# A change to a kernel

A Trainium2 kernel in raw Bass. Each change is traced through the code before it is run; then its result is given, and at the end why.

## The inputs

From the reference program:

~~~python
D_MODEL = 1024
BATCH = 1
SEQ = 1024
DEPTH = 1
GRID_W = 64
CTX_LEN = 256
HGRN_HEADS = 4
HGRN_KEY = 128
HGRN_VAL = 128
HGRN_KDIM = HGRN_HEADS * HGRN_KEY
HGRN_WIDTH = HGRN_HEADS * HGRN_VAL
CONV_WIDTH = D_MODEL - HGRN_WIDTH
CONV_KERNEL = 31
CONV_PAD = CONV_KERNEL // 2
CHUNK = 64
D_FF = (((8 * D_MODEL + 2) // 3 + 255) // 256) * 256
N_MOD = 6
EPS = 1e-6
F_MIN = 1e-30
PROJ_SIZES = (HGRN_KDIM, HGRN_KDIM, HGRN_KDIM, HGRN_WIDTH, HGRN_WIDTH, CONV_WIDTH, CONV_WIDTH)
D_IN = sum(PROJ_SIZES)
kernel_name = "hybrid_hgrn2_conformer_dit_block"
_drawn_inputs = setup_inputs
def setup_inputs(seed: int = 0) -> dict:
    key = jax.random.key(seed)
    ks = jax.random.split(key, 24)
    f32 = jnp.float32
    nrm = lambda k, shape, s: jax.random.normal(k, shape, f32) * s
    gain = lambda k, shape: 1.0 + 0.05 * jax.random.normal(k, shape, f32)
    return {
        "x": nrm(ks[0], (BATCH, SEQ, D_MODEL), 1.0),
        "c": nrm(ks[1], (BATCH, D_MODEL), 1.0),
        "ctx": nrm(ks[2], (BATCH, CTX_LEN, D_MODEL), 1.0),
        "c_ctx": nrm(ks[3], (D_MODEL,), 1.0),
        "w_mod": nrm(ks[4], (DEPTH, D_MODEL, N_MOD * D_MODEL), 0.5 * D_MODEL ** -0.5),
        "b_mod": nrm(ks[5], (DEPTH, N_MOD * D_MODEL), 0.02),
        "pre_mix_g": gain(ks[6], (DEPTH, D_MODEL)),
        "post_mix_g": gain(ks[7], (DEPTH, D_MODEL)),
        "pre_ffn_g": gain(ks[8], (DEPTH, D_MODEL)),
        "post_ffn_g": gain(ks[9], (DEPTH, D_MODEL)),
        "w_in": nrm(ks[10], (DEPTH, D_MODEL, D_IN), D_MODEL ** -0.5),
        "w_out": nrm(ks[11], (DEPTH, D_MODEL, D_MODEL), D_MODEL ** -0.5),
        "hgrn_lb_fwd": nrm(ks[12], (DEPTH, HGRN_KDIM), 1.0),
        "hgrn_lb_bwd": nrm(ks[13], (DEPTH, HGRN_KDIM), 1.0),
        "hgrn_onorm_g": gain(ks[14], (DEPTH, HGRN_VAL)),
        "conv_dw_w": nrm(ks[15], (DEPTH, CONV_KERNEL, CONV_WIDTH), CONV_KERNEL ** -0.5),
        "conv_dw_b": nrm(ks[16], (DEPTH, CONV_WIDTH), 0.02),
        "conv_ln_g": gain(ks[17], (DEPTH, CONV_WIDTH)),
        "conv_ln_b": nrm(ks[18], (DEPTH, CONV_WIDTH), 0.02),
        "ffn_w_gate": nrm(ks[19], (DEPTH, D_MODEL, D_FF), D_MODEL ** -0.5),
        "ffn_w_up": nrm(ks[20], (DEPTH, D_MODEL, D_FF), D_MODEL ** -0.5),
        "ffn_w_down": nrm(ks[21], (DEPTH, D_FF, D_MODEL), D_FF ** -0.5),
    }
def setup_inputs(seed=0):
    import zlib
    import numpy as np
    out = dict(_drawn_inputs(seed))
    spreads = {}
    factors = {'ctx': 8.0,
     'c_ctx': 8.0,
     'post_mix_g': 3.716,
     'pre_ffn_g': 2.999,
     'post_ffn_g': 3.787,
     'hgrn_onorm_g': 5.134,
     'conv_dw_b': 7.192,
     'conv_ln_g': 4.607,
     'conv_ln_b': 21.7}
    for name, (base, spread) in spreads.items():
        noise = np.random.default_rng([zlib.crc32(name.encode()), seed]).standard_normal(out[name].shape)
        drawn = base * np.exp(spread * noise) if base else spread * noise
        out[name] = __import__('jax').numpy.asarray(drawn.astype(out[name].dtype))
    for name, factor in factors.items():
        out[name] = (out[name] * factor).astype(out[name].dtype)
    return out
~~~

## The kernel

This version passes the check below. Parts that the changes do not touch are left out, as marked.

~~~python
from contextlib import ExitStack
import numpy as np
import concourse.bass as bass
from concourse import mybir
F32 = mybir.dt.float32
F32R = mybir.dt.float32r
U8 = mybir.dt.uint8
ALU = mybir.AluOpType
ACT = mybir.ActivationFunctionType
P = 128
DM = 1024
KT = DM // P
SEQ = 1024
CTX = 256
TOK = CTX + SEQ
XT, CT = SEQ // P, CTX // P
NT = XT + CT
HEADS = 4
GRID = 64
ROWS = SEQ // GRID
TAPS = 31
PAD = TAPS // 2
DFF = 2816
FT = DFF // P
EPS = 1e-6
F_MIN = 1e-30
# ... lines 27 to 32 stand in the diff
TILES = [("b", 3072), ("a", 2560), ("ff", 512), ("fb", 1024), ("q", 0), ("g", 2048), ("v", 1536)]
# ... lines 34 to 39 stand in the diff
GRING = 3
GEMM_BY = ["dve" if k in ("g", "a") else "act" for _, k, _ in UNITS]
SCAN = 3
USES = [("level", l, hf) for l in range(LEVELS + 1) for hf in range(2)]
_scan = [[("turn", g, d) for d in range(2)] for g in range(SCAN)], [[("outer", g, d) for d in range(2)] for g in range(SCAN)]
# ... lines 45 to 51 left out
LRING, LBASE = 5, 3
# ... lines 53 to 60 left out
TURN_AT, OUTER_AT = 8, 9
OUT_AT = 12
PE_STEPS = [[] for _ in UNITS]
for _i, _u in enumerate(USES):
# ... lines 65 to 75 stand in the diff
TAIL = [("sum", 0), ("sum", 1), ("part", 4, 0), ("part", 4, 1), ("part", 5, 0), ("var",), ("part", 5, 1),
        ("rb", 0), ("rb", 1), ("part", 6, 0), ("part", 6, 1), ("part", 7, 0), ("part", 7, 1)]
TAIL += [("full", t, n) for t in range(4) for n in range(2)] + [("gate", 0), ("gate", 1)]
TAIL_BY = ["dve" if u[0] in ("sum", "rb") else "act" for u in TAIL]
TAIL_AT = [0, 0, 2, 2, 3, 3, 4, 4, 4, 5, 5, 6, 6, 7, 7, 8, 8, 9, 10, 10, 11, 12, 12]
TRING = 3
LAST_EARLY = TAIL.index(("full", 3, 1))
def taps_after(after, u):
    return range(sum(after[:u]), sum(after[:u + 1]))
N_GACT, N_GDVE = GEMM_BY.count("act"), GEMM_BY.count("dve")
# ... lines 86 to 88 left out
BODY_STEPS = 41
# ... lines 90 to 95 left out
    return max(u for u, (q, kind, _) in enumerate(UNITS) if q == p and kind != "vt")
def kernel_program(nc, x, ctx, w_mod, w_in, w_out, ffn_w_gate, ffn_w_up, ffn_w_down,
                   conv_dw_w, vectors, ident_in, masks_in, out):
    with ExitStack() as es:
        free = [(nc.sbuf_base + 31) // 32 * 32]
        spot = {}
        def sb(name, shape, dt=F32, offset=None):
            if offset is None:
                offset = free[0]
                free[0] += (int(np.prod(shape[1:])) * (1 if dt == U8 else 4) + 31) // 32 * 32
            spot[name] = offset
            return nc.alloc_sbuf_tensor_at(name, shape, dt, offset=offset)
        RAW = 3
# ... lines 109 to 113 left out
        RAW0 = free[0]
# ... lines 115 to 118 left out
        ident = sb("ident", [P, P])
        masks = sb("masks", [P, LEVELS, P], U8)
        vec = sb("vec", [P, NVEC])
        taps = sb("taps", [P, 4, TAPS])
        mod = sb("mod", [P, 6, KT, 2])
        gain = sb("gain", [P, KT, 2])
        gain2 = sb("gain2", [P, KT])
        gate = sb("gate", [P, 2, KT])
        silc = sb("silc", [P, KT, 32])
# ... lines 128 to 131 left out
        ones = sb("ones", [P, P])
        eps = sb("eps", [P, 1])
        ss = sb("ss", [P, 2, NT])
        rr = sb("rr", [P, 2, NT])
# ... lines 136 to 138 left out
        hT = sb("hT", [P, 2, KT, TOK], F32R)
        A0 = spot["hT"]
        cat = sb("cat", [P, 8, SEQ])
        W0 = free[0]
        F = sb("F", [P, 2, TOK])
        K = sb("K", [P, 2, TOK])
# ... lines 145 to 147 left out
        V = sb("V", [P, NT, P])
        AT = sb("AT", [P, SEQ])
        S = sb("S", [P, 2, XT, P])
        KC = sb("KC", [P, SEQ], offset=spot["S"])
        KTok = sb("KTok", [P, 2, 3, P])
        free[0] += 1024
# ... lines 154 to 168 stand in the diff
        sig_t = sb("sigt", [P, 8, DM], offset=A0)
        WO_AT = {0: A0 + 32768, 1: A0 + 40960, 2: A0 + 49152, 3: A0 + 49152, 4: A0 + 57344, 5: A0 + 65536,
                 6: A0 + 73728, 7: RAW0 + 20480}
        wo_t = [sb(f"wo{k}", [P, 2, DM], F32R, offset=WO_AT[k]) for k in range(KT)]
        wo_in = [sb(f"woin{k}", [P, 2, DM], offset=WO_AT[k]) for k in range(KT)]
        PART_AT = [spot["conv_u"]] + [RAW0 + 4096 * i for i in range(5)] + [W0, W0 + 4096]
        part = [sb(f"part{t}", [P, DM], offset=PART_AT[t]) for t in range(XT)]
# ... lines 176 to 194 left out
        def h2_block(t, q):
            sl = slice((t % 4) * P, (t % 4 + 1) * P)
# ... lines 197 to 211 left out
        bank = [es.enter_context(nc.psum_tensor(f"bank{i}", [P, BANK], F32)) for i in range(8)]
        x1_dram = nc.dram_tensor("x1_scratch", [SEQ, DM], F32, kind="Internal").ap()
        def sem(name):
            return es.enter_context(nc.semaphore(name))
        small_in = sem("small_in")
        x_in = [sem(f"x_in{i}") for i in range(NT)]
        mod_in = [sem(f"mod_in{i}") for i in range(KT)]
        raw_in = [sem(f"raw_in{i}") for i in range(RAW)]
        x1_in = [sem(f"x1_in{i}") for i in range(3)]
        x1_store = [sem(f"x1_store{i}") for i in range(3)]
        res_in = [sem(f"res_in{i}") for i in range(XT)]
        slot_in = [sem(f"slot_in{i}") for i in range(6)]
        wo_sem = [sem(f"wo_in{i}") for i in range(KT)]
        out_done = [sem(f"out_done{i}") for i in range(XT)]
        pe_cols, cols_done, sil_sig, lb_exp = sem("pe_cols"), sem("cols_done"), sem("sil_sig"), sem("lb_exp")
# ... lines 227 to 234 stand in the diff
        k_ready, kc_ready, q_ready = sem("k_ready"), sem("kc_ready"), sem("q_ready")
        state_done, sq_ready, rs_ready, conv_done = sem("state_done"), sem("sq_ready"), sem("rs_ready"), sem("conv_done")
        tail_full, tail_act, tail_dve = sem("tail_full"), sem("tail_act"), sem("tail_dve")
        ln_centred, ln_square, ln_sum = sem("ln_centred"), sem("ln_square"), sem("ln_sum")
        ln_root, ln_rstd, ln_normed, ln_sig, ln_out = (sem("ln_root"), sem("ln_rstd"), sem("ln_normed"),
                                                       sem("ln_sig"), sem("ln_out"))
        cat_hi, cat_lo, o_hi, o_lo = sem("cat_hi"), sem("cat_lo"), sem("o_hi"), sem("o_lo")
        last_hi, last_lo, mix_sum = sem("last_hi"), sem("last_lo"), sem("mix_sum")
        g_full, g_done = sem("g_full"), sem("g_done")
        mix_full, mix_root, mix_done, x1_root = sem("mix_full"), sem("mix_root"), sem("mix_done"), sem("x1_root")
        h2_used = sem("h2_used")
        x2_ready, h2_full, h2_free, h2_hi, h2_lo = (sem("x2_ready"), sem("h2_full"), sem("h2_free"),
# ... lines 247 to 265 left out
        def first(s):
            return isinstance(s, int) and s == 0
        def cat_tile(i):
            return cat[:, bass.ds(i, 1), :].rearrange("p o n -> p (o n)")
        def tap_views(h, n):
            k = n + (n >= PAD)
            t0, t1 = max(0, PAD - k), GRID - max(0, k - PAD)
            out = cat_tile(h + 4).rearrange("p (r c) -> p r c", c=GRID)[:, :, t0:t1]
            src = conv_u[:].rearrange("p (r c) -> p r c", c=GRID)[:, :, t0 + k - PAD:t1 + k - PAD]
# ... lines 275 to 281 left out
        wm = w_mod.rearrange("l (k p) (m n) -> (l m) k p n", p=P, m=6)
        win = w_in.rearrange("l (k p) n -> (l p) k n", p=P)
        wo = w_out.rearrange("l (k p) n -> (l k) p n", p=P)
        wg = ffn_w_gate.rearrange("l (k p) n -> (l p) k n", p=P)
# ... lines 286 to 292 stand in the diff
        def head_fill(s, p):
            mine = SLOT_TILES[SLOT[p]]
            return s * len(mine) + (mine.index(p) + 1)
        def ffn_rounds(eng, body):
            body(0, 0)
            body(1, 1)
            with eng.Fori(0, (NGROUP - 3) // 2) as r:
                body(r * 2 + 2, 0)
                body(r * 2 + 3, 1)
            body(NGROUP - 1, (NGROUP - 1) % 2)
        def gu_no(n, j):
            return j if first(n) else n * 6 + (j - 2)
        def down_no(n, j):
# ... lines 306 to 311 stand in the diff
            sp.dma_start(vrow[0:NVEC, :], vectors).then_inc(small_in, 16)
            sp.dma_start(trow[0:TAPS, :], conv_dw_w.rearrange("l t n -> (l t) n")).then_inc(small_in, 16)
            sp.dma_start(ident[:], ident_in).then_inc(small_in, 16)
            sp.dma_start(mask32[:], masks_in).then_inc(small_in, 16)
            def load_x(t):
                n = TORD[t]
                sp.dma_start(xst[:, t, :], cf[n] if n < CT else xf[n - CT]).then_inc(x_in[t], 16)
            def load_mod(n):
                for k in range(KT):
                    if n:
                        sp.wait_ge(mod_full, (n - 1) * KT + k + 1)
                    sp.dma_start(mraw[:, k, :], wm[MODS[n], k]).then_inc(mod_in[k], 16)
            def load_chunk(c):
                if c < NCH:
                    sp.wait_ge(mod_full, 2 * KT)
                else:
                    sp.wait_ge(mod_used, c - NCH + 1)
                sp.dma_start(mraw[:, CHUNK_AT[c % NCH], :], wm[MODS[2 + c // KT], c % KT]).then_inc(chunk_in[c % NCH], 16)
            def load_tile(s, p):
                col = (s - 1) * P + (P + TILES[p][1])
                mine = SLOT_TILES[SLOT[p]]
                k = mine.index(p)
                if k:
                    sp.wait_ge(gemm_full, s * NUNIT + (last_unit(mine[k - 1]) + 1))
                elif not first(s):
# ... lines 337 to 358 stand in the diff
            def load_ffn(i, n, kind):
                row = n * 2 + int(kind[1])
                at = row if kind[0] == "d" else row * P
                at = at if isinstance(at, int) else sp.snap(at)
                if kind[0] == "d":
                    sp.dma_start(slot_raw[i][:, 1, :].rearrange("p (o n) -> p o n", o=1),
                                 wd[bass.ds(at, 1)].rearrange("o p n -> p o n")).then_inc(slot_in[i], 16)
                else:
                    w = wg if kind[0] == "g" else wu
                    sp.dma_start(slot_raw[i][:, 1, :].rearrange("p (k n) -> p k n", k=KT),
                                 w[:, :, bass.ds(at, P)]).then_inc(slot_in[i], 16)
# ... lines 370 to 417 left out
        def _(pe):
            def mm(o, l, r, start, stop):
                return pe.matmul(o, l, r, start=start, stop=stop, skip_group_check=True)
# ... lines 421 to 430 left out
            def mod_step(n, k):
                b0, bt = LBASE + 2 * n, 7
                if k < KT:
                    pe.wait_ge(mod_in[k], 16 * (n + 1))
                    for q in range(2):
                        g = 32 * (2 * (k % 2) + q)
                        ins = mm(bank[b0][g:g + 32, :], silc[:, k, :], mraw[:, k, q * BANK:(q + 1) * BANK],
                                 k < 2, k >= KT - 2)
                    ins.then_inc(mod_full, 1)
                else:
                    pe.wait_ge(mod_row, n + 1)
                    if n:
                        pe.wait_ge(mod_done, n)
                    for j in range(KT):
# ... lines 445 to 475 stand in the diff
                    pe.wait_ge(w_lo, s * NTILE + (p + 1))
# ... lines 477 to 482 stand in the diff
                    for t in range(min(4, NT - 4 * n)):
                        ins = pe.transpose(b[:, t * P:(t + 1) * P], vT[:, n % 2, t * P:(t + 1) * P], ident[:])
                else:
# ... lines 486 to 491 stand in the diff
            def use(h, i):
                kind, a1, a2 = USES[i]
                b = bank[LBASE + i % LRING]
                wait_bank(USE_BY, LRING, i, h, use_act, use_dve)
# ... lines 496 to 527 left out
                elif kind == "o":
# ... lines 529 to 532 left out
                    for cc in range(4):
                        ch = a1 * 4 + cc
                        o = b[:, cc * P:(cc + 1) * P]
                        sl = slice(ch * P, (ch + 1) * P)
# ... lines 537 to 539 left out
                elif kind == "ssq":
                    pe.wait_ge(sq_ready, h * 2 + 2)
                    for ch in range(XT):
                        ins = mm(b[:, ch:ch + 1], AT[:, ch * P:(ch + 1) * P], ones[:, 0:1], True, True)
                else:
                    if a1 == 0:
                        pe.wait_ge(rs_ready, h + 1)
                    for cc in range(4):
# ... lines 548 to 573 stand in the diff
                u = TAIL[i]
                b = bank[i % TRING]
                if i >= TRING:
                    who = TAIL_BY[i - TRING]
                    pe.wait_ge(tail_act if who == "act" else tail_dve, ordinal(TAIL_BY, i - TRING) + 1)
                if u[0] == "sum":
                    if u[1] == 0:
                        pe.wait_ge(conv_done, HEADS)
# ... lines 582 to 713 left out
        def _(act):
# ... lines 715 to 721 left out
            def x_rms(t):
                act.wait_ge(x_in[t], 16)
                if step.n:
                    step.wait()
                step(act.activation(junk[:], xst[:, t, :], ACT.Square, accum_out=ss[:, 0, t:t + 1]))
                step.wait()
                act.activation(ss[:, 1, t:t + 1], ss[:, 0, t:t + 1], ACT.Sqrt, bias=eps[:], scale=1.0 / DM).then_inc(x_root, 1)
            def mod_rows(n):
                act.wait_ge(mod_full, KT * (n + 1))
                act.activation(mrow[:, n % 2, :], bank[LBASE + 2 * n][:], ACT.Copy).then_inc(mod_row, 1)
            act.sem_inc(gemm_act, N_GACT)
            act.sem_inc(use_act, N_UACT)
# ... lines 734 to 749 stand in the diff
                    return
                act.wait_ge(gemm_full, s * NUNIT + (u + 1))
                b = bank[u % GRING]
                sl = slice(n * BANK, (n + 1) * BANK)
                if kind in ("ff", "fb"):
# ... lines 755 to 757 left out
                    act.activation(F[:, 0 if kind == "ff" else 1, n * BANK:n * BANK + w], b[:, 0:w],
                                   ACT.Sigmoid).then_inc(gemm_act, 1)
                elif kind == "q":
                    act.activation(qraw[:, sl], b[:], ACT.Copy, scale=float(P) ** -0.5).then_inc(gemm_act, 1)
# ... lines 762 to 800 left out
            def act_body(s, gemm, rec, more):
                for u in range(NUNIT):
                    p, _, n = UNITS[u]
# ... lines 804 to 808 left out
                    if u == last_unit(NTILE - 2) + 2 and more:
                        head_hi(s + 1, 0)
                    if n == 0 and 1 <= p < NTILE - 1 and p != NTILE - 2:
                        head_hi(s, p + 1)
                    if rec:
                        for i in PE_STEPS[u]:
                            act_use(s - 1, i)
# ... lines 816 to 824 stand in the diff
                act.wait_ge(wo_sem[k], 16)
                act.activation(wo_t[k][:, 0], wo_in[k][:, 1], ACT.Copy).then_inc(o_hi, 1)
            def cat_parts(k, hf=None):
                sl = slice(0, SEQ) if hf is None else slice(hf * BANK, (hf + 1) * BANK)
                act.activation(cat_hi_t[:, k, sl], cat[:, k, sl], ACT.Copy).then_inc(cat_hi if k != 3 else last_hi, 1)
            def squares(hf):
                for j in range(4):
                    sl = slice(hf * BANK, (hf + 1) * BANK)
                    act.wait_ge(ln_centred, 4 * hf + j + 1)
                    act.activation(sig_t[:, 4 + j, sl], cat[:, 4 + j, sl], ACT.Square).then_inc(ln_square, 1)
            def ln_roots():
                i = TAIL.index(("var",))
                act.wait_ge(tail_full, i + 1)
                act.activation(lss[:, 0, :], bank[i % TRING][:, 0:XT], ACT.Sqrt, bias=eps[:],
                               scale=1.0 / BANK).then_inc(tail_act, 1)
            def swish_sig(hf):
                for j in range(4):
                    sl = slice(hf * BANK, (hf + 1) * BANK)
# ... lines 843 to 913 left out
            def mix_root_(t):
# ... lines 915 to 917 left out
                act.activation(rr[:, 1, t:t + 1], ss[:, 1, t:t + 1], ACT.Sqrt, bias=eps[:],
                               scale=1.0 / DM).then_inc(mix_root, 1)
            def x1_root_(t):
# ... lines 921 to 923 left out
                act.activation(rr[:, 0, t:t + 1], ss[:, 0, t:t + 1], ACT.Sqrt, bias=eps[:],
                               scale=1.0 / DM).then_inc(x1_root, 1)
            def h2_part(t):
# ... lines 927 to 929 left out
                for k in range(4, KT):
                    step(act.activation(h2f[:, k, :], bank[7][:, (k - 4) * P:(k - 3) * P], ACT.Identity,
                                        scale=gain2[:, k:k + 1], bias=mod[:, 3, k, 0:1]))
# ... lines 933 to 943 left out
            def act_pair(n, pair, par):
# ... lines 945 to 950 left out
                for p in range(2):
                    pos = 2 * pair + p
                    fi, hf, _ = gu_at(n, pos)
# ... lines 954 to 983 left out
            for t in range(XT):
# ... lines 985 to 988 left out
                act.activation(rr[:, 0, t:t + 1], ss[:, 0, t:t + 1], ACT.Sqrt, bias=eps[:],
                               scale=1.0 / DM).then_inc(y_root, 1)
        @block.gpsimd
        def _(pool):
            def lo_part(lo, full, hi):
                return pool.tensor_tensor(lo, full, hi.bitcast(F32), ALU.subtract)
# ... lines 995 to 1006 stand in the diff
                for p in range(NTILE):
                    head_lo(s, p)
            def wo_lo(i):
                k = WO_ORDER[i]
                pool.wait_ge(o_hi, i + 1)
                lo_part(wo_t[k][:, 1], wo_in[k][:, 1], wo_t[k][:, 0]).then_inc(o_lo, 1)
            def cat_low(i):
                k, hf = (i, None) if i < len(EARLY) else CAT_ORDER[i - len(EARLY)]
                sl = slice(0, SEQ) if hf is None else slice(hf * BANK, (hf + 1) * BANK)
                pool.wait_ge(cat_hi, i + 1)
                lo_part(cat_lo_t[:, k, sl], cat[:, k, sl], cat_hi_t[:, k, sl]).then_inc(cat_lo, 1)
# ... lines 1018 to 1045 left out
        def _(dve):
# ... lines 1047 to 1063 left out
            dve.tensor_tensor(silc[:, :, 0:2].rearrange("p k a -> p a k"), silt[:],
                              vec[:, 0:2 * KT].rearrange("p (a k) -> p a k", a=2), ALU.mult).then_inc(cols_done, 1)
# ... lines 1066 to 1070 left out
            step(dve.tensor_tensor(lb[:, 0, :], lbt[:, 0, :], lbt[:, 0, :], ALU.subtract))
            step.wait()
            step(dve.tensor_scalar(lb[:, 1, :], lb[:, 0, :], -1.0, 1.0, ALU.mult, ALU.add))
            step(dve.tensor_scalar(lb[:, 2, :], lb[:, 0, :], 1.0, -1.0, ALU.mult, ALU.add))
            def norm_x(t):
# ... lines 1076 to 1082 stand in the diff
                if n < 2:
                    c0 = n * 2 * KT
# ... lines 1085 to 1131 stand in the diff
                sl = slice(n * BANK, (n + 1) * BANK)
                if kind == "g":
                    dve.wait_ge(g_sig, s * 2 + (n + 1))
                    dve.tensor_tensor(cat_tile(s)[:, sl], b[:], cat_tile(s)[:, sl], ALU.mult).then_inc(gemm_dve, 1)
                elif kind == "a":
                    dve.wait_ge(gemm_full, s * NUNIT + (u + 1))
                    dve.wait_ge(gemm_act, s * N_GACT + (N_GACT + n + 1))
                    c = cat_tile(s + 4)[:, sl]
                    dve.tensor_tensor(conv_u[:, sl], b[:], c, ALU.mult).then_inc(gemm_dve, 1)
            def conv_start(h):
                dve.wait_ge(gemm_dve, h * N_GDVE + N_GDVE + 2)
                c = cat_tile(h + 4)
                bias = vec[:, bass.ds(h + R_DWB, 1)]
                conv_last[0] = step(dve.tensor_scalar(c, conv_u[:], tap_weight(h, PAD), bias, ALU.mult, ALU.add))
            def conv_tap(h, n):
                out, src, w = tap_views(h, n)
# ... lines 1148 to 1169 left out
            def rec_level(h, l, part):
                bs = 1 << (l - 1)
                half = TOK // 2
# ... lines 1173 to 1207 left out
            def rec_states(h, g):
                for d in range(2):
                    i = USES.index(("outer", g, d))
                    dve.wait_ge(use_full, h * NUSE + (i + 1))
                    for j in range(3):
                        n = 3 * g + j
                        src = bank[LBASE + i % LRING][:, j * P:(j + 1) * P]
# ... lines 1215 to 1230 left out
            def rec_out(h, u):
# ... lines 1232 to 1242 left out
                elif u == OUT_AT + 2:
                    for hf in range(2):
# ... lines 1245 to 1248 left out
                        dve.tensor_tensor(c, bank[LBASE + i % LRING][:], c, ALU.mult).then_inc(use_dve, 1)
            def rec_step(h, u, part):
# ... lines 1251 to 1255 left out
                elif level:
                    rec_level(h, level, part)
                elif part == 0:
                    pass
                elif OUTER_AT <= u < OUTER_AT + SCAN:
# ... lines 1261 to 1267 stand in the diff
                        rec_step(s - 1, u, 0)
                    if UNITS[u][1:] == ("a", 1):
                        conv_start(s)
                    for n in taps_after(taps, u):
# ... lines 1272 to 1290 stand in the diff
                for j in range(4):
                    c = cat[:, 4 + j, hf * BANK:(hf + 1) * BANK]
                    ins = dve.scalar_tensor_tensor(c, bank[i % TRING][:], -1.0 / BANK, c, ALU.mult, ALU.add)
                    ins.then_inc(ln_centred, 1)
                dve.wait_ge(ln_centred, 4 * hf + 4)
                dve.sem_inc(tail_dve, 1)
            def sum_squares():
# ... lines 1298 to 1300 left out
                dve.tensor_tensor(sig_t[:, 4], sig_t[:, 4], sig_t[:, 5], ALU.add).then_inc(ln_sum, 1)
# ... lines 1302 to 1304 left out
            def normed(hf):
                i = TAIL.index(("rb", hf))
                dve.wait_ge(tail_full, i + 1)
                for j in range(4):
                    c = cat[:, 4 + j, hf * BANK:(hf + 1) * BANK]
                    dve.tensor_tensor(c, bank[i % TRING][:], c, ALU.mult).then_inc(ln_normed, 1)
                dve.wait_ge(ln_normed, 4 * hf + 4)
                dve.sem_inc(tail_dve, 1)
            def swish(hf):
                for j in range(4):
                    sl = slice(hf * BANK, (hf + 1) * BANK)
                    dve.wait_ge(ln_sig, 4 * hf + j + 1)
                    dve.tensor_tensor(cat[:, 4 + j, sl], cat[:, 4 + j, sl], sig_t[:, 4 + j, sl], ALU.mult).then_inc(ln_out, 1)
# ... lines 1318 to 1324 stand in the diff
                    sum_squares()
                elif u == 3:
                    rstds()
                elif u == 4 or u == 5:
                    normed(u - 4)
                elif u == 6 or u == 7:
                    swish(u - 6)
            for hf in range(2):
                sl = slice(hf * BANK, (hf + 1) * BANK)
                dve.wait_ge(last_hi, hf + 1)
                dve.tensor_tensor(cat_lo_t[:, 3, sl], cat[:, 3, sl], cat_hi_t[:, 3, sl].bitcast(F32),
                                  ALU.subtract).then_inc(last_lo, 1)
            def mix_add(t):
                if t == 0:
                    dve.wait_ge(tail_act, TAIL_BY.count("act"))
                for n in range(2):
                    sl = slice(n * BANK, (n + 1) * BANK)
# ... lines 1342 to 1378 left out
            def dve_pair(n, pair, par):
# ... lines 1380 to 1390 left out
                for p in range(2):
                    pos = 2 * pair + p
                    fi, hf, _ = gu_at(n, pos)
# ... lines 1394 to 1396 left out
                    sl = slice(hf * BANK, (hf + 1) * BANK)
                    dve.tensor_tensor(mid[:, par, fi, 1, sl], mid32[:, p, :], mid[:, par, fi, 0, sl].bitcast(F32),
                                      ALU.subtract).then_inc(mid_lo, 1)
            def dve_down(n, t, banks=4, halves=(0, 1)):
                for hf in halves:
                    i = 2 * t + hf
                    b = bank[(4 + i) % 8] if banks == 8 else bank[4 + i % 4]
                    sl = slice(hf * BANK, (hf + 1) * BANK)
# ... lines 1405 to 1464 left out
~~~

## The check

Each version is built for the chip and then run in the instruction-level simulator with its race detector on. The run must end, and the outputs must be finite and agree with the reference within bounds. A version can fail by a data race, a semaphore race, a deadlock, NaN or inf, wrong values, a read of memory that it has not written, or a refusal by the build. The simulator fills memory that was never written with NaN and refuses most reads of bytes that still belong to an earlier tile.

## Change 1, to the kernel above

~~~diff
--- before.py
+++ after.py
@@ -27,6 +27,8 @@
 BANK = 512
 LEVELS = 7
 TORD = list(range(CT, NT)) + list(range(CT))
+GROUPS = [range(0, 4), range(4, 8), range(8, 10)]
+XBANK = [0, 1, 2, 4, 6, 3, 5, 7] + [3 + r % 5 for r in range(16)]
 R_C, R_CC, R_BM, R_PREM, R_PREF, R_POSTM, R_POSTF, R_LBF, R_LBB, R_DWB, R_LNG, R_LNB, R_ON = (
     0, 8, 16, 64, 72, 80, 88, 96, 100, 104, 108, 112, 116)
 NVEC = 117
@@ -34,6 +36,7 @@
 NTILE = len(TILES)
 UNITS = [(p, kind, n) for p, (kind, _) in enumerate(TILES)
          for n in range(3 if kind in ("ff", "fb", "v") else 2)]
+UNITS[1], UNITS[2] = UNITS[2], UNITS[1]
 UNITS.insert(-1, (NTILE - 1, "vt", 0))
 UNITS += [(NTILE - 1, "vt", 1), (NTILE - 1, "vt", 2)]
 NUNIT = len(UNITS)
@@ -65,11 +68,12 @@
     _at = {"level": LEVEL_AT[_u[1] % 8], "turn": TURN_AT + _u[1], "outer": OUTER_AT + _u[1], "o": OUT_AT,
            "ssq": OUT_AT + 1, "rb": OUT_AT + 2}[_u[0]]
     PE_STEPS[_at].append(_i)
-CHUNKS_AFTER = [4, 4, 4, 4, 4, 4, 4, 4]
-TAPS_FIRST = [0, 0, 0, 0, 0, 0, 0, 0, 3, 3, 3, 3, 3, 3, 2, 2, 2, 2, 2, 2]
+CHUNKS_FIRST = [0, 2, 2, 2, 2, 2, 2, 2, 2]
+CHUNK_LATE = [3, 5, 7, 9, 11, 13, 15, 17]
+TAPS_FIRST = [0, 0, 0, 1, 1, 1, 1, 1, 1, 3, 3, 3, 3, 2, 2, 2, 2, 2, 2, 0]
 TAPS_AFTER = [0, 0, 0, 0, 1, 1, 1, 1, 3, 2, 4, 4, 3, 3, 3, 3, 0, 1, 0, 0]
 assert sum(TAPS_FIRST) == sum(TAPS_AFTER) == TAPS - 1
-assert sum(CHUNKS_AFTER) == 4 * KT
+assert sum(CHUNKS_FIRST) == 2 * KT and len(CHUNK_LATE) == KT
 WO_ORDER = [0, 1, 2, 4, 5, 6, 7, 3]
 CAT_ORDER = [(k, hf) for hf in range(2) for k in range(4, 8)]
 EARLY = [0, 1, 2]
@@ -154,15 +158,16 @@
         conv_u = sb("conv_u", [P, SEQ])
         assert free[0] <= nc.sbuf_usable_end, (free[0], nc.sbuf_usable_end)
         xst = sb("xst", [P, NT, DM], offset=W0)
-        xfull = sb("xfull", [P, 2, KT, P], offset=W0 + 40960)
+        xfull = sb("xfull", [P, 4, BANK], offset=W0 + 40960)
         vrow = sb("vrow", [P, P], offset=W0 + 49152)
         trow = sb("trow", [P, 4 * P], offset=W0 + 49152 + 512)
         junk = sb("junk", [P, DM], offset=W0 + 49152 + 2560)
         mask32 = sb("mask32", [P, LEVELS, P], offset=W0 + 49152 + 2560 + 4096)
         mraw = sb("mraw", [P, KT, DM], offset=spot["cat"])
         mrow = sb("mrow", [P, 2, BANK], offset=A0 + 32768)
-        macc = sb("macc", [P, 4, DM], offset=spot["K"])
+        macc = sb("macc", [P, DM], offset=spot["K"])
         vT = sb("vT", [P, 2, BANK], offset=RAW0 + RAW * 2 * DM * 4)
+        diag = sb("diag", [P, 8, P], offset=RAW0 + RAW * 2 * DM * 4)
         arena = sb("arena", [P, 28 * DM], offset=A0)
         cat_hi_t = sb("cathi", [P, 8, DM], F32R, offset=A0)
         cat_lo_t = sb("catlo", [P, 8, DM], F32R, offset=spot["cat"])
@@ -227,8 +232,9 @@
         mod_full, mod_row, mod_turned, mod_done = (sem("mod_full"), sem("mod_row"), sem("mod_turned"),
                                                    sem("mod_done"))
         chunk_in, mod_used = [sem(f"chunk_in{i}") for i in range(6)], sem("mod_used")
-        x_root, xn_ready, xp_full, xp_free = sem("x_root"), sem("xn_ready"), sem("xp_full"), sem("xp_free")
-        h_hi, h_lo = sem("h_hi"), sem("h_lo")
+        x_root, xn_ready, xp_full = sem("x_root"), sem("xn_ready"), sem("xp_full")
+        x_hi, x_full = sem("x_hi"), sem("x_full")
+        lo_dve, lo_pool, late_in = sem("lo_dve"), sem("lo_pool"), sem("late_in")
         w_hi, w_lo = sem("w_hi"), sem("w_lo")
         gemm_full, gemm_act, gemm_dve, g_sig = sem("gemm_full"), sem("gemm_act"), sem("gemm_dve"), sem("g_sig")
         use_full, use_act, use_dve = sem("use_full"), sem("use_act"), sem("use_dve")
@@ -286,7 +292,7 @@
         wu = ffn_w_up.rearrange("l (k p) n -> (l p) k n", p=P)
         wd = ffn_w_down.rearrange("l (k p) n -> (l k) p n", p=P)
         MODS = [1, 0, 2, 3, 4, 5]
-        CHUNK_AT = [1, 2, 3, 5, 6, 7]
+        CHUNK_AT = [1, 2, 5, 6, 7]
         NCH = len(CHUNK_AT)
         SLOT = [0, 1, 2, 0, 1, 2, 1]
         SLOT_TILES = [[p for p in range(NTILE) if SLOT[p] == r] for r in range(RAW)]
@@ -306,6 +312,12 @@
             if last(n):
                 return 6 * NGROUP - 2 + j
             return n * 6 + (8 + j)
+        def x_part(i):
+            g, k = i // KT, i % KT
+            t0, n = TORD[GROUPS[g][0]] * P, len(GROUPS[g]) * P
+            a = 1 if g == 2 else 0
+            return (slice(t0, t0 + n), bank[XBANK[i]][:, 0:n], xfull[:, i % 4, 0:n],
+                    gain[:, k, a:a + 1], mod[:, 0, k, a:a + 1])
         block = es.enter_context(nc.Block())
         @block.sync
         def _(sp):
@@ -337,22 +349,42 @@
                     sp.wait_ge(gemm_full, s * NUNIT + (last_unit(mine[-1]) + 1 - NUNIT))
                 sp.dma_start(ring_in[SLOT[p]][:, 1, :].rearrange("p (k n) -> p k n", k=KT),
                              win[:, :, bass.ds(col, P)]).then_inc(raw_in[SLOT[p]], 16)
+            def load_late(s, k):
+                sp.wait_ge(mod_used, s * KT + (KT + k))
+                sp.dma_start(mraw[:, 7, :].rearrange("p (o n) -> p o n", o=1),
+                             wm[bass.ds(sp.snap(s + 3), 1), k].rearrange("o p n -> p o n")).then_inc(late_in, 16)
             load_mod(0)
-            for t in range(2):
+            for t in range(4):
                 load_x(t)
-                load_tile(0, t)
+            load_tile(0, 0)
             load_mod(1)
-            for t in range(2, NT):
+            load_tile(0, 1)
+            for t in range(4, NT):
                 load_x(t)
             load_tile(0, 2)
-            for c in range(4 * KT):
-                if c in (12, 18, 24):
-                    load_tile(0, c // 6 + 1)
+            for c in range(2 * KT):
+                if c in (10, 12):
+                    load_tile(0, c // 2 - 2)
                 load_chunk(c)
+            load_tile(0, 5)
+            load_tile(1, 0)
             load_tile(0, 6)
-            with sp.Fori(1, HEADS) as s:
-                for p in range(NTILE):
-                    load_tile(s, p)
+            with sp.Fori(1, HEADS - 1) as s:
+                load_tile(s, 1)
+                load_tile(s, 2)
+                load_late(s, 0)
+                load_tile(s, 3)
+                load_tile(s, 4)
+                load_late(s, 1)
+                load_tile(s, 5)
+                for k in range(2, 5):
+                    load_late(s, k)
+                load_tile(s, 6)
+                load_tile(s + 1, 0)
+                for k in range(5, KT):
+                    load_late(s, k)
+            for p in range(1, NTILE):
+                load_tile(HEADS - 1, p)
             sp.wait_ge(gemm_full, HEADS * NUNIT)
             for k in WO_ORDER[:-1]:
                 sp.dma_start(wo_in[k][:, 1, :], wo[k]).then_inc(wo_sem[k], 16)
@@ -445,31 +477,38 @@
                         c0 = n * 2 * KT + 2 * j
                         ins = mm(bank[bt][:, c0:c0 + 2], mrow[:, n % 2, (j % 4) * P:(j % 4 + 1) * P], sel[:, j // 4, :], True, True)
                     ins.then_inc(mod_turned, 1)
-            def mod_sum(n):
-                pe.wait_ge(mod_used, (n - 1) * KT)
+            def mod_sum(s, src, out):
+                pe.wait_ge(mod_used, s * KT + 2 * KT)
                 for j in range(KT):
-                    ins = mm(bank[LBASE + n - 2][:, j:j + 1], macc[:, n - 2, j * P:(j + 1) * P], ones[:, 0:1], True, True)
+                    ins = mm(out[:, j:j + 1], src[:, j * P:(j + 1) * P], ones[:, 0:1], True, True)
                 ins.then_inc(mod_turned, 1)
+            def turn_x(i):
+                g, k = i // KT, i % KT
+                if k == 0:
+                    pe.wait_ge(xn_ready, GROUPS[g][-1] + 1)
+                if i == 5:
+                    pe.wait_ge(mod_done, 2)
+                earlier = [j for j in range(i) if XBANK[j] == XBANK[i]]
+                if earlier:
+                    pe.wait_ge(x_hi, earlier[-1] + 1)
+                    pe.wait_ge(x_full, earlier[-1] + 1)
+                for c, t in enumerate(GROUPS[g]):
+                    ins = mm(bank[XBANK[i]][:, c * P:(c + 1) * P], xst[:, t, k * P:(k + 1) * P], diag[:, t % 8, :],
+                             True, True)
+                ins.then_inc(xp_full, 1)
             pe.wait_ge(cols_done, 2)
-            for n in range(2):
-                for k in range(KT + 1):
-                    mod_step(n, k)
-            def turn_x(t):
-                pe.wait_ge(xn_ready, t + 1)
-                for half in range(2):
-                    n = 2 * t + half
-                    if n >= 4:
-                        pe.wait_ge(xp_free, n - 3)
-                    for k in range(4):
-                        kk = half * 4 + k
-                        ins = pe.transpose(bank[LBASE + n % 4][:, k * P:(k + 1) * P], xst[:, t, kk * P:(kk + 1) * P],
-                                           ident[:])
-                    ins.then_inc(xp_full, 1)
+            for k in range(KT + 1):
+                mod_step(0, k)
+            for k in range(KT + 1):
+                mod_step(1, k)
+                if k == 3:
+                    for i in range(5):
+                        turn_x(i)
             def wait_bank(by, ring, i, s, act_sem, dve_sem):
                 who, k, ago = ring_wait(by, ring, i)
                 n = by.count(who)
                 pe.wait_ge(act_sem if who == "act" else dve_sem, s * n + ((1 - ago) * n + k + 1))
-            def project(s, u):
+            def project(s, u, row=True):
                 p, kind, n = UNITS[u]
                 b = bank[u % GRING]
                 if n == 0 and kind != "vt":
@@ -477,6 +516,8 @@
                 wait_bank(GEMM_BY, GRING, u, s, gemm_act, gemm_dve)
                 def w(k):
                     return [ring[SLOT[p]][:, q, k * P:(k + 1) * P] for q in range(2)]
+                if u == NUNIT - 1 and row:
+                    mod_sum(s, cat[:, 3], b[:, 2 * P:])
                 if kind == "vt":
                     v = UNITS.index((p, "v", n))
                     pe.wait_ge(gemm_act, s * N_GACT + (N_GACT + ordinal(GEMM_BY, v) + 1))
@@ -486,6 +527,9 @@
                     t0 = n * BANK if kind in ("ff", "fb", "v") else CTX + n * BANK
                     wd_ = min(BANK, TOK - t0)
                     for k in range(KT):
+                        if first(s) and u in (0, 2, 4):
+                            i = u // 2 * KT + k
+                            pe.wait_ge(lo_pool if i % 2 else lo_dve, i // 2 + 1)
                         ins = product(b[:, 0:wd_], w(k), [hT[:, q, k, t0:t0 + wd_] for q in range(2)],
                                       k == 0, k == KT - 1)
                 ins.then_inc(gemm_full, 1)
@@ -548,26 +592,27 @@
                         ins = mm(b[:, cc * P:(cc + 1) * P], view(hss, XT + a1 * 4 + cc, [(0, P)]), ident[:],
                                  True, True)
                 ins.then_inc(use_full, 1)
-            for t in range(7):
-                turn_x(t)
-            pe.wait_ge(h_lo, 4)
+            for i in range(5, KT):
+                turn_x(i)
             project(0, 0)
-            for t in range(7, NT):
-                turn_x(t)
-            for u in range(1, NUNIT):
-                if u == 1 or u == 4:
-                    pe.wait_ge(h_lo, 8 if u == 1 else NT)
+            project(0, 1)
+            for i in range(KT, 3 * KT):
+                turn_x(i)
+            for u in range(2, NUNIT):
                 project(0, u)
-            pe.wait_ge(xp_free, 2 * NT)
-            pe.wait_ge(mod_done, 2)
-            for n in range(2, 6):
-                mod_sum(n)
-            pe.wait_ge(mod_done, 6)
-            with pe.Fori(1, HEADS) as s:
+                if u == 13:
+                    mod_sum(-1, macc[:], bank[LBASE])
+            def pe_step(s, row):
                 for u in range(NUNIT):
-                    project(s, u)
+                    if u == (NUNIT - 1) % GRING:
+                        pe.wait_ge(mod_done, s + 3)
+                    project(s, u, row)
                     for i in PE_STEPS[u]:
                         use(s - 1, i)
+            pe.wait_ge(mod_done, 3)
+            with pe.Fori(1, HEADS - 1) as s:
+                pe_step(s, True)
+            pe_step(HEADS - 1, False)
             pe.wait_ge(gemm_act, (HEADS + 1) * N_GACT)
             pe.wait_ge(gemm_dve, (HEADS + 1) * N_GDVE)
             def tail(i):
@@ -734,16 +779,28 @@
             def head_hi(s, p):
                 act.wait_ge(raw_in[SLOT[p]], head_fill(s, p) * 16)
                 act.activation(ring[SLOT[p]][:, 0], ring_in[SLOT[p]][:, 1], ACT.Copy).then_inc(w_hi, 1)
+            def part_hi(i):
+                sl, src, _, scale, shift = x_part(i)
+                act.wait_ge(mod_done, 2)
+                act.wait_ge(xp_full, i + 1)
+                act.activation(hT[:, 0, i % KT, sl], src, ACT.Identity, scale=scale, bias=shift).then_inc(x_hi, 1)
             mod_rows(0)
-            for t in range(2):
+            for t in range(4):
                 x_rms(t)
-                head_hi(0, t)
+            head_hi(0, 0)
             mod_rows(1)
-            for t in range(NT):
-                if t + 2 < NT:
-                    x_rms(t + 2)
-                act.wait_ge(xp_free, 2 * t + 2)
-                act.activation(hT[:, 0, :, TORD[t] * P:(TORD[t] + 1) * P], xfull[:, t % 2], ACT.Copy).then_inc(h_hi, 1)
+            for i in range(KT):
+                part_hi(i)
+            for t in range(4, 8):
+                if t == 5:
+                    head_hi(0, 1)
+                x_rms(t)
+            for i in range(KT, 2 * KT):
+                part_hi(i)
+                if i % KT in (3, 5):
+                    x_rms(7 + i % KT // 2)
+            for i in range(2 * KT, 3 * KT):
+                part_hi(i)
             def evac(s, u):
                 p, kind, n = UNITS[u]
                 if kind == "a":
@@ -816,9 +873,10 @@
                         if u in LEVEL_AT[:-1]:
                             level_keys(s - 1, LEVEL_AT.index(u) + 1)
             act_body(0, True, False, True)
-            act.wait_ge(mod_used, 4 * KT)
+            act.wait_ge(mod_used, 2 * KT)
             with act.Fori(1, HEADS - 1) as s:
                 act_body(s, True, True, True)
+            act.wait_ge(mod_turned, 6)
             act_body(HEADS - 1, True, True, False)
             def wo_hi(i):
                 k = WO_ORDER[i]
@@ -995,12 +1053,13 @@
             def head_lo(s, p):
                 pool.wait_ge(w_hi, s * NTILE + (p + 1))
                 lo_part(ring[SLOT[p]][:, 1], ring_in[SLOT[p]][:, 1], ring[SLOT[p]][:, 0]).then_inc(w_lo, 1)
-            for p in range(2):
-                head_lo(0, p)
-            for t in range(NT):
-                pool.wait_ge(h_hi, t + 1)
-                sl = slice(TORD[t] * P, (TORD[t] + 1) * P)
-                lo_part(hT[:, 1, :, sl], xfull[:, t % 2], hT[:, 0, :, sl]).then_inc(h_lo, 1)
+            for g in range(3):
+                if g < 2:
+                    head_lo(0, g)
+                for i in range(g * KT + 1, (g + 1) * KT, 2):
+                    sl, _, full, _, _ = x_part(i)
+                    pool.wait_ge(x_full, i + 1)
+                    lo_part(hT[:, 1, i % KT, sl], full, hT[:, 0, i % KT, sl]).then_inc(lo_pool, 1)
             for p in range(2, NTILE):
                 head_lo(0, p)
             with pool.Fori(1, HEADS) as s:
@@ -1076,7 +1135,9 @@
                 dve.wait_ge(x_root, t + 1)
                 step(dve.reciprocal(rr[:, 0, t:t + 1], ss[:, 1, t:t + 1]))
                 step.wait()
-                dve.tensor_scalar(xst[:, t, :], xst[:, t, :], rr[:, 0, t:t + 1], None, ALU.mult).then_inc(xn_ready, 1)
+                if t >= 8:
+                    dve.wait_ge(xp_full, KT)
+                dve.tensor_scalar(diag[:, t % 8, :], ident[:], rr[:, 0, t:t + 1], None, ALU.mult).then_inc(xn_ready, 1)
             def mod_take(n):
                 m = MODS[n]
                 dve.wait_ge(mod_turned, n + 1)
@@ -1085,47 +1146,70 @@
                     dve.tensor_tensor(mod[:, m], bank[7][:, c0:c0 + 2 * KT].rearrange("p (k a) -> p k a", a=2),
                                       view(vec, R_BM + m * KT, [(1, KT), (0, 2)]), ALU.add).then_inc(mod_done, 1)
                 else:
-                    dve.tensor_tensor(mod[:, m, :, 0], bank[LBASE + n - 2][:, 0:KT],
+                    dve.tensor_tensor(mod[:, m, :, 0], bank[LBASE][:, 0:KT],
                                       vec[:, R_BM + m * KT:R_BM + (m + 1) * KT], ALU.add).then_inc(mod_done, 1)
                 dve.wait_ge(mod_done, n + 1)
-                one = mod[:, m, :, 0]
                 if m == 1:
                     step(dve.scalar_tensor_tensor(gain[:], mod[:, m], 1.0, view(vec, R_PREM, [(1, KT), (0, 2)]),
                                                   ALU.add, ALU.mult))
-                elif m == 4:
-                    step(dve.scalar_tensor_tensor(gain2[:], one, 1.0, vec[:, R_PREF:R_PREF + KT], ALU.add, ALU.mult))
-                elif m in (2, 5):
-                    g, r0 = (0, R_POSTM) if m == 2 else (1, R_POSTF)
-                    step(dve.tensor_tensor(gate[:, g], one, vec[:, r0:r0 + KT], ALU.mult))
+                elif m == 2:
+                    step(dve.tensor_tensor(gate[:, 0], mod[:, m, :, 0], vec[:, R_POSTM:R_POSTM + KT], ALU.mult))
+            def late_take(s):
+                dve.wait_ge(mod_turned, s + 3)
+                dve.wait_ge(gemm_act, s * N_GACT + N_GACT)
+                b = bank[(NUNIT - 1) % GRING][:, 2 * P:2 * P + KT]
+                dve.tensor_tensor(mod[:, bass.ds(s + 2, 1), :, 0:1], b.rearrange("p (o k a) -> p o k a", o=1, a=1),
+                                  vec[:, bass.ds(s * KT + (R_BM + 2 * KT), KT)].rearrange("p (o k a) -> p o k a", o=1, a=1),
+                                  ALU.add).then_inc(mod_done, 1)
+            def late_gains():
+                dve.wait_ge(mod_done, 6)
+                step(dve.scalar_tensor_tensor(gain2[:], mod[:, 4, :, 0], 1.0, vec[:, R_PREF:R_PREF + KT], ALU.add, ALU.mult))
+                step(dve.tensor_tensor(gate[:, 1], mod[:, 5, :, 0], vec[:, R_POSTF:R_POSTF + KT], ALU.mult))
+            def late_chunk(s, k):
+                dve.wait_ge(late_in, s * (16 * KT) + 16 * (k + 1 - KT))
+                src, w, acc = mraw[:, 7, :], silc[:, k, 0:1], cat[:, 3]
+                if k == 0:
+                    ins = dve.tensor_scalar(acc, src, w, None, ALU.mult)
+                else:
+                    dve.wait_ge(mod_used, s * KT + (KT + k))
+                    ins = dve.scalar_tensor_tensor(acc, src, w, acc, ALU.mult, ALU.add)
+                ins.then_inc(mod_used, 1)
             def mod_chunk(c):
                 dve.wait_ge(chunk_in[c % NCH], 16 * (c // NCH + 1))
                 n, k = c // KT, c % KT
-                src, w, acc = mraw[:, CHUNK_AT[c % NCH], :], silc[:, k, 0:1], macc[:, n, :]
+                src, w, acc = mraw[:, CHUNK_AT[c % NCH], :], silc[:, k, 0:1], cat[:, 3] if n else macc[:]
                 if k == 0:
                     ins = dve.tensor_scalar(acc, src, w, None, ALU.mult)
                 else:
                     dve.wait_ge(mod_used, c)
                     ins = dve.scalar_tensor_tensor(acc, src, w, acc, ALU.mult, ALU.add)
                 ins.then_inc(mod_used, 1)
-            norm_x(0)
-            norm_x(1)
+            def part_full(i):
+                _, src, full, scale, shift = x_part(i)
+                dve.wait_ge(x_hi, i + 1)
+                if i >= 4 and i % 2:
+                    dve.wait_ge(lo_pool, (i - 4) // 2 + 1)
+                elif i >= 4:
+                    dve.wait_ge(lo_dve, (i - 4) // 2 + 1)
+                dve.tensor_scalar(full, src, scale, shift, ALU.mult, ALU.add).then_inc(x_full, 1)
+            def part_lo(i):
+                sl, _, full, _, _ = x_part(i)
+                dve.wait_ge(x_full, i + 1)
+                dve.tensor_tensor(hT[:, 1, i % KT, sl], full, hT[:, 0, i % KT, sl].bitcast(F32),
+                                  ALU.subtract).then_inc(lo_dve, 1)
             mod_take(0)
+            for t in GROUPS[0]:
+                norm_x(t)
             mod_take(1)
             step.wait()
-            for t in range(NT):
-                a = 1 if TORD[t] < CT else 0
-                for k in range(KT):
-                    if k % 4 == 0:
-                        dve.wait_ge(xp_full, 2 * t + k // 4 + 1)
-                    if k == 0 and t >= 2:
-                        dve.wait_ge(h_lo, t - 1)
-                    ins = dve.tensor_scalar(xfull[:, t % 2, k, :],
-                                            bank[LBASE + (2 * t + k // 4) % 4][:, (k % 4) * P:(k % 4 + 1) * P],
-                                            gain[:, k, a:a + 1], mod[:, 0, k, a:a + 1], ALU.mult, ALU.add)
-                    if k % 4 == 3:
-                        ins.then_inc(xp_free, 1)
-                if t + 2 < NT:
-                    norm_x(t + 2)
+            for g in range(3):
+                if g:
+                    for t in GROUPS[g]:
+                        norm_x(t)
+                for i in range(g * KT, (g + 1) * KT, 2):
+                    part_full(i)
+                    part_full(i + 1)
+                    part_lo(i)
             def take(s, u):
                 _, kind, n = UNITS[u]
                 b = bank[u % GRING]
@@ -1261,7 +1345,7 @@
                     rec_states(h, u - OUTER_AT)
                 else:
                     rec_out(h, u)
-            def dve_body(s, rec, taps):
+            def dve_body(s, rec, taps, more):
                 for u in range(NUNIT):
                     take(s, u)
                     if rec:
@@ -1272,19 +1356,24 @@
                         conv_tap(s, n)
                     if rec:
                         rec_step(s - 1, u, 1)
+                        if u == 0:
+                            late_take(s)
+                        if more and u in CHUNK_LATE:
+                            late_chunk(s, CHUNK_LATE.index(u))
                     else:
-                        for c in taps_after(CHUNKS_AFTER, u):
+                        for c in taps_after(CHUNKS_FIRST, u):
                             mod_chunk(c)
+                        if u == 15:
+                            mod_take(2)
                 conv_end()
-            dve_body(0, False, TAPS_FIRST)
-            for n in range(2, 6):
-                mod_take(n)
+            dve_body(0, False, TAPS_FIRST, True)
             base = step.n
-            with dve.Fori(1, HEADS) as s:
+            with dve.Fori(1, HEADS - 1) as s:
                 step.base, step.n = s * BODY_STEPS + (base - BODY_STEPS), 0
-                dve_body(s, True, TAPS_AFTER)
+                dve_body(s, True, TAPS_AFTER, True)
                 assert step.n == BODY_STEPS, step.n
-            step.base, step.n = base + (HEADS - 1) * BODY_STEPS, 0
+            step.base, step.n = base + (HEADS - 2) * BODY_STEPS, 0
+            dve_body(HEADS - 1, True, TAPS_AFTER, False)
             def centre(hf):
                 i = TAIL.index(("sum", hf))
                 dve.wait_ge(tail_full, i + 1)
@@ -1318,7 +1407,9 @@
             for u in range(OUT_AT + 3):
                 rec_step(HEADS - 1, u, 0)
                 rec_step(HEADS - 1, u, 1)
-                if u == 1:
+                if u == 0:
+                    late_gains()
+                elif u == 1:
                     centre(0)
                     centre(1)
                 elif u == 2:
~~~

### Trace

1. Hunks in order.
   - Constants: GROUPS, XBANK.
   - UNITS[1] and UNITS[2] swap, giving b0,a0,b1,a1.
   - CHUNKS_FIRST, CHUNK_LATE and TAPS_FIRST replace the old schedules.
   - Buffers: xfull becomes four slots of 512 columns, macc one row at K, diag sits at vT.
   - Semaphores: x_hi, x_full, lo_dve, lo_pool and late_in are added. xp_free, h_hi and h_lo go.
   - CHUNK_AT loses row 3; x_part is added.
   - sync: new load order, load_late into mraw[:,7].
   - PE: mod_sum(s), turn_x as a matmul with diag, waits inside `project`, pe_step.
   - ACT: part_hi, waits on mod_used 16 and mod_turned 6. Pool: odd parts.
   - DVE: diag, late_take, late_chunk, part_full, part_lo, late_gains, split loop.

2. Units. There are 17 tile units plus 3 vt, so NUNIT=20; vt2 is u=19, in bank 19%3=1. GEMM_BY is computed after the swap. a0 needs the first ACT evacuation (b0, u=0) and a1 the second (b1, u=2), matching `N_GACT + n + 1`. a0 and a1 remain the first two DVE evacuations, so conv_start's +2 holds. TAPS_FIRST is 6+12+12=30, the first tap coming at u=3 after conv_start. CHUNKS_FIRST totals 16. The hidden lines 804-808 place some head_hi calls; nothing printed ties them to a0 evacuation.

3. Can the x prologue deadlock? PE runs mod_step(0), then mod_step(1,0..3), then turn_x(0..4), which needs xn_ready 4. DVE gets there after mod_take(0), which needs mod_turned 1 and so ACT's mod_rows(0). ACT then does x_rms(0..3), and only later mod_rows(1), which PE's mod_step(1,8) needs. sync loads x 0..3 and tile 0 before load_mod(1), so head_hi(0,0) does not block mod_rows(1). The chain runs.

4. PSUM. Parts 0..4 use banks 0,1,2,4,6; the mod steps use 3, 5 and 7. Part 5 in bank 3 waits mod_done 2, and parts 6 and 7 follow on PE. Part 8 in bank 3 waits x_hi 6 and x_full 6. Part 23 is bank 3 again, after part 18. ACT reads a bank first, and DVE's part_full waits x_hi i+1, so the two readers never meet. project(0,0) writes bank 0 after lo_dve 1, which implies both reads of part 0. Its later k waits cover parts 1 and 2 before banks 1 and 2 are reused.

5. Counts of lo. Even i goes to DVE, odd i to Pool, each giving i//2+1. PE asks for the same: u=0 parts 0..7 (tokens 256..767), u=2 parts 8..15 (768..1279), u=4 parts 16..23 (0..255). a0 at u=1 reads only tokens 256..767. xfull slot reuse at i=5 waits lo_pool 1, which is part 1; at i=22 it waits lo_dve 10, which is part 18. Pool waits x_full, which follows x_hi, so hi is present.

6. Are the gains ready when ACT reads them? `gain` is a stepped write in mod_take(0). Each following norm_x calls step.wait before its diag write, and mod_done 2 comes after. ACT waits mod_done 2, so it is ordered. mrow overlaps hT k=6 from token 512. PE's reads of mrow precede mod_turned 2 and therefore mod_done 2, so part_hi(6) is safe.

7. diag: norm_x(8) and (9) reuse slots 0 and 1 after xp_full 8, when PE has finished group 0. The matmul computes x.T @ diag(r), the transposed scaled block. vT shares these bytes, but its first use is at v units, after PE's turns. x_rms(7 + i%8//2) gives 8 and 9.

8. Overlap of macc with xst tiles 2 and 3 (bytes 10240..14336 from W0): DVE reaches mod_chunk only after all x_full, so PE's reads are over. F over xst is written from u=4, later still. conv_u starts at 41984 plus the hidden lines 145-147 from W0. Whether it touches Pool's last xfull reads is not shown, and the diff moves neither region's end.

9. Rows 2 and 3. mod_sum(-1) waits mod_used 8, reached at DVE u=4, and writes bank 3 after u=13. Part 23's reads ended before u=4's matmul. mod_take(2) at u=15 waits mod_turned 3; PE waits mod_done 3 before the loop uses bank 3. mod_sum(0) waits 16 and writes bank 1 columns 256..263. vt2 transposes fill columns 0..255. A start flag clears only bits, by the Trainium skill's PSUM page, so the row data survives.

10. late_take(1) waits mod_turned 4 and gemm_act 2*N_GACT, that is, the primed count plus all of s=0 including vt2. It reads bank 1 with neither ACT nor PE there: pe_step waits mod_done s+3=4 at u=1, the unit that rewrites bank 1. DVE issues late_take at u=0, so it needs none of PE's uses in that body. For s=3, turned 6 and done 6 match. Indices: s+2 gives rows 3,4,5; load_late's s+3 gives rows 4,5 for s=1,2; row 3 came from the first body. Each operand has three free dimensions and only one is in PSUM.

11. late_chunk: s=1,k=0 waits late_in 16, and s=2,k=7 waits 256. mod_used values 16+k and 24+k match the loads, so one DMA is in flight on late_in. The k=0 overwrite of cat[:,3] follows late_take, hence PE's read of the preceding row. mod_sum(1) waits 24 and mod_sum(2) waits 32.

12. Do cat tiles collide with these rows? Tiles 3 and 7 belong to head 3. ACT's `act.wait_ge(mod_turned, 6)` precedes act_body(3), implying mod_used 32 and every late DMA consumed. Tiles 1, 2, 5 and 6 held chunks; ACT waits mod_used 16 before s=1. Head 0's own work in body 0 touches tiles 0 and 4 only.

13. sync ordering. Tile (0,3) waits gemm_full 3 and (0,4) waits 4; chunk 15 waits mod_used 11, at DVE u=6. (1,0) waits 10 and (0,6) waits 12. In the loop, load_tile(s,6) comes behind load_late(s,4), which needs DVE's u=9 chunk. PE can go to u=13 without tile 6, so no cycle appears. load_late(s,7) needs DVE u=15 and precedes (s+1,1), which needs gemm 18 anyway. The last head loads p=1..6, with p=0 already loaded at s=2.

14. Steps. The late work adds none inside the loop, so 41 stands. Bases are base, base+41, base+82. late_gains waits mod_done 6; its two steps precede the later step.wait calls and the x2 work that leads to ACT's use of gain2.

15. Forecast: no failure is found. The riskiest new access is the read of the row in bank 1 beside vt2, closed by `dve.wait_ge(gemm_act, s * N_GACT + N_GACT)` and PE's mod_done wait. The remaining doubt is in the omitted head_hi and layout lines.

Verdict before the run: it passes the check (chance of passing: 80 in 100).

### Result

The version passed the check. It also gave the right result on a Trainium2 chip.

## Why change 1 passed

A near version failed with a data race:

~~~text
RaceCondition: Single-core race (core 0)
WRITE(K_77) without proper synchronization with prior op READ(macc_95) which is PE instruction #558, but this WRITE is only synchronized with PE instructions through #477.
Prior Instruction I-1277 :  PE Matmult wait:S[mod_used]>=16 out=[dt.float32@bank1_set+256:[[512, 128], [1, 1]]] in=[dt.float32@ones_68_set:[[128, 128], [1, 1]], dt.float32@macc_95_set+1024:[[2048, 128], [1, 128]]] start_tensor_calc=True stop_tensor_calc=True tile_size=(128, 128) tile_position=(0, 0) 
[cut]
~~~

From that version to this one:

~~~diff
--- before.py
+++ after.py
@@ -166,5 +166,5 @@
         mraw = sb("mraw", [P, KT, DM], offset=spot["cat"])
         mrow = sb("mrow", [P, 2, BANK], offset=A0 + 32768)
-        macc = sb("macc", [P, 2, DM], offset=spot["K"])
+        macc = sb("macc", [P, DM], offset=spot["K"])
         vT = sb("vT", [P, 2, BANK], offset=RAW0 + RAW * 2 * DM * 4)
         diag = sb("diag", [P, 8, P], offset=RAW0 + RAW * 2 * DM * 4)
@@ -293,5 +293,5 @@
         wd = ffn_w_down.rearrange("l (k p) n -> (l k) p n", p=P)
         MODS = [1, 0, 2, 3, 4, 5]
-        CHUNK_AT = [1, 2, 3, 5, 6, 7]
+        CHUNK_AT = [1, 2, 5, 6, 7]
         NCH = len(CHUNK_AT)
         SLOT = [0, 1, 2, 0, 1, 2, 1]
@@ -518,5 +518,5 @@
                     return [ring[SLOT[p]][:, q, k * P:(k + 1) * P] for q in range(2)]
                 if u == NUNIT - 1 and row:
-                    mod_sum(s, macc[:, 1] if first(s) else cat[:, 3], b[:, 2 * P:])
+                    mod_sum(s, cat[:, 3], b[:, 2 * P:])
                 if kind == "vt":
                     v = UNITS.index((p, "v", n))
@@ -602,5 +602,5 @@
                 project(0, u)
                 if u == 13:
-                    mod_sum(-1, macc[:, 0], bank[LBASE])
+                    mod_sum(-1, macc[:], bank[LBASE])
             def pe_step(s, row):
                 for u in range(NUNIT):
@@ -1178,5 +1178,5 @@
                 dve.wait_ge(chunk_in[c % NCH], 16 * (c // NCH + 1))
                 n, k = c // KT, c % KT
-                src, w, acc = mraw[:, CHUNK_AT[c % NCH], :], silc[:, k, 0:1], macc[:, n, :]
+                src, w, acc = mraw[:, CHUNK_AT[c % NCH], :], silc[:, k, 0:1], cat[:, 3] if n else macc[:]
                 if k == 0:
                     ins = dve.tensor_scalar(acc, src, w, None, ALU.mult)
~~~

The fragile place is the lifetime of the last row summed during the first body. `mod_sum(0)` runs on PE just before vt2, late in s=0. Its operand bytes must stay untouched until PE has read them.

The near version kept that row in `macc[:, 1]`, inside K's bytes. The message names the read: a PE Matmult with `wait:S[mod_used]>=16`, output at bank1+256, input at macc+1024. It also names a write to K synchronized with PE only through #477, while the read is #558. The writer's engine and line are cut or left out.

In this version the row is `cat[:, 3]`. Its next writer is `late_chunk(1, 0)` on DVE at u=3. DVE has already issued `late_take(1)` at u=0, whose `dve.wait_ge(mod_turned, s + 3)` asks for 4, the increment on the last matmul of `mod_sum(0)`. ACT stays off tile 3 until `act.wait_ge(mod_turned, 6)`. `CHUNK_AT` drops row 3, so no later chunk load lands on the accumulator.

The deciding rule is the message's: a write over aliased bytes needs a synchronization that covers the earlier read. The remaining `macc` row is read after u=13, and DVE waits mod_turned 3 at u=15. Whether that wait is what orders K's writer is not shown, but the checker accepted it.

The trace in hindsight. The forecast was right. Step 11 decided it: the overwrite of `cat[:,3]` follows `late_take`, and step 10 gives the mod_turned 4 wait. Step 12 adds the ACT gate at 6. One gap remains: step 8 checks `macc` against earlier xst and never asks who writes K after PE reads `macc`, the hazard that broke the near version. The pass settles that for this layout in the checker, as well as step 8's doubt about conv_u and xfull and step 2's about the left-out head_hi placements. Steps 2 and 8 touched left-out lines and said so.

To carry over. When an accumulator is placed over another buffer and its reader moves later, find the next writer under every name of those bytes and the wait in that writer's engine that covers the last read, not only who used the bytes before.
